# A change to a kernel

A Trainium2 kernel in Tile. Each change is traced through the code before it is run; then its result is given, and at the end why.

## The inputs

From the reference program:

~~~python
D_MODEL = 1024
BATCH = 1
SEQ = 512
DEPTH = 1
DEC_BATCH = 8
DEC_SEQ = 1
PAST_LEN = 1024
PAGE_SIZE = 128
N_HEADS = 8
HEAD_DIM = 64
D_ATTN = N_HEADS * HEAD_DIM
D_CONV = 512
CONV_W = 3
D_FF = -(-8 * D_MODEL // (3 * 256)) * 256
Q_BLOCK = 128
ALPHA = (2 * DEPTH) ** 0.25
BETA = (8 * DEPTH) ** -0.25
LN_EPS = 1e-5
SCALE = HEAD_DIM ** -0.5
OFF_Q = 0
OFF_K = OFF_Q + D_ATTN
OFF_V = OFF_K + D_ATTN
OFF_F = OFF_V + D_ATTN
OFF_H = OFF_F + N_HEADS
OFF_B = OFF_H + D_CONV
OFF_C = OFF_B + D_CONV
OFF_G = OFF_C + D_CONV
D_IN = OFF_G + 2 * D_MODEL
kernel_name = "fox_shortconv_gated_hybrid_step"
~~~

The reference program's inputs, by name, type and shape:

~~~text
x_prompt: float32 [1, 512, 1024]
x_sample: float32 [8, 1, 1024]
cache_k: float32 [1, 80, 128, 8, 64]
cache_v: float32 [1, 80, 128, 8, 64]
cache_logf: float32 [1, 80, 128, 8]
state_conv: float32 [1, 8, 2, 512]
page_table: int32 [8, 8]
w_in: float32 [1, 1024, 5128]
b_f: float32 [1, 8]
b_gate: float32 [1, 2048]
conv_w: float32 [1, 3, 512]
w_attn_proj: float32 [1, 512, 1024]
w_conv_proj: float32 [1, 512, 1024]
w_out: float32 [1, 1024, 1024]
ln1_g: float32 [1, 1024]
ln1_b: float32 [1, 1024]
w_gate_up: float32 [1, 1024, 5632]
w_down: float32 [1, 2816, 1024]
ln2_g: float32 [1, 1024]
ln2_b: float32 [1, 1024]
~~~

## The kernel

This version passes the check below.

~~~python
import heapq
import itertools
from contextlib import ExitStack
import numpy as np
import concourse.bass as bass
import concourse.tile as tile
from concourse import mybir
F32 = mybir.dt.float32
F32R = mybir.dt.float32r
I32 = mybir.dt.int32
AF = mybir.ActivationFunctionType
ALU = mybir.AluOpType
AX = mybir.AxisListType
P = 128
TP = 512
TS = 8
T = TP + TS
NA = T // 2
NH = 8
HD = 64
D = 1024
KD = D // P
DFF = 2816
KF = DFF // P
ALPHA = 2.0 ** 0.25
EPS = 1e-5
SCALE = HD ** -0.5
NPOOL = 80
ND = 4
NCH = HD // ND
NEG = -1.0e30
O0 = 512 - NA
BY_HAND = {mybir.EngineType.PE, mybir.EngineType.DVE, mybir.EngineType.Activation}
LAG = 1.2
STEP, LAG_T, LAG_V = 2.6, 5.0, 2.4
LAG_D, SLACK, RING = 9.0, 0.2, 6.4
NF1, NSP, NF2, NS2 = 2, 4, 5, 4
SEQ = "q0 f q1 k0 v0 q2 q3 k1 v1 c0 h0 k2 v2 b0 c1 h1 b1 k3 v3 c2 h2 b2 c3 h3 b3 g0 g1"
COUNT = itertools.count()
def r(ap):
    return ap.bitcast(F32)
class Vec:
    def __init__(self, s):
        self.s = s
    def __getattr__(self, name):
        f, s = getattr(self.s.nc.vector, name), self.s
        def call(out, *a, **k):
            n = 1
            for x in out.shape[1:]:
                n *= x
            rate = 6.4e-3 if name == "reciprocal" else 0.53e-3 if name == "tensor_scalar" else 1.05e-3
            s.dve = max(s.dve, s.pe) + 0.07 + n * rate
            return f(out, *a, **k)
        return call
class K:
    def __init__(self, tc, wpool, psum, plan):
        self.tc, self.nc, self.wpool, self.psum = tc, tc.nc, wpool, psum
        self.plan, self.raw, self.hl, self.kept = iter(plan), [], [], {}
        self.pe, self.dve, self.later, self.fill = 0.0, 0.0, [], []
        self.v, self.extra = Vec(self), 0.0
    def after(self, us, fn, *args, must=True):
        heapq.heappush(self.later, (self.pe + us, next(COUNT), must, fn, args))
    def chain(self, *steps, must=True):
        us = 0
        for dt, fn in steps:
            us += dt
            self.after(us, fn, must=must)
    def fire(self):
        _, _, _, fn, args = heapq.heappop(self.later)
        fn(*args)
    def run(self, us):
        end, self.extra = self.pe + us + self.extra, 0.0
        while self.later and self.later[0][0] <= end:
            self.pe = max(self.pe, self.later[0][0])
            self.fire()
        self.pe = max(self.pe, end)
        while self.fill and self.fill[0][0] <= self.pe and self.dve < self.pe + SLACK:
            self.fill.pop(0)[1]()
    def drain(self, every=False):
        while any(e[2] or every for e in self.later) or every and self.fill:
            if self.later and not (every and self.fill and self.fill[0][0] < self.later[0][0]):
                self.pe = max(self.pe, self.later[0][0])
                self.fire()
            else:
                self.fill.pop(0)[1]()
    def hi(self, hi, src):
        self.nc.scalar.copy(hi, src)
    def lo(self, lo, src, hi):
        self.v.tensor_tensor(lo, src, r(hi), ALU.subtract)
    def split(self, hi, lo, src, lag=LAG):
        self.hi(hi, src)
        self.after(lag, self.lo, lo, src, hi)
    def load(self):
        w = next(self.plan, None)
        if w is not None:
            n = w.shape[-1]
            t = self.wpool.tile([P, 1024], F32, tag="wr", bufs=3, name="wr")
            self.nc.sync.dma_start(t[:, :n], w)
            self.raw.append((t, n, w))
    def prepare(self):
        if not self.raw:
            return
        t, n, w = self.raw.pop(0)
        h, l = self.kept.get(id(w)) or [self.wpool.tile([P, 1024], F32R, tag=g, bufs=2, name=g) for g in ("wh", "wl")]
        cols = [slice(0, n // 2), slice(n // 2, n)]
        steps = [(self.hi, h[:, c], t[:, c]) for c in cols] + [(self.lo, l[:, c], t[:, c], h[:, c]) for c in cols]
        self.hl.append((h, l, w, steps))
    def weights(self, want, us):
        if not self.hl:
            self.prepare()
        h, l, w, steps = self.hl.pop(0)
        assert w is want
        while steps:
            self.step(steps)
        self.load()
        self.after(0.1 * us, self.next_split, us)
        return h, l
    def next_split(self, us):
        self.prepare()
        if self.hl:
            steps = self.hl[-1][3]
            for n in range(4):
                self.after(0.15 * us * n + (0.1 * us if n > 1 else 0), self.step, steps)
    def step(self, steps):
        if steps:
            fn, *args = steps.pop(0)
            fn(*args)
    def mm(self, outs, w, xh, xl, ks, off=0, start=True, stop=True):
        nc = self.nc
        wh, wl = w
        nk = len(ks)
        for n, k in enumerate(ks):
            c = off + n * P
            for p, (a, b) in enumerate(((wh, xh), (wh, xl), (wl, xh))):
                for ap, c0 in outs:
                    nc.tensor.matmul(ap, a[:, c:c + P], b[k][:, c0:c0 + ap.shape[-1]],
                                     start=start and n == 0 and p == 0, stop=stop and n == nk - 1 and p == 2)
            self.run(KT * len(outs))
    def ps_full(self):
        t = self.psum.tile([P, 1024], F32, tag="ps", bufs=2, name="ps")
        return t[:, O0:O0 + T], [(t[:, O0:512], 0), (t[:, 512:512 + T - NA], NA)]
    def ps_one(self):
        return self.psum.tile([P, 512], F32, tag="b1", bufs=4, name="b1")
KT = 0.333
class Norm:
    def __init__(self, s, c0, y, res, nf, pool, ones, gb, out):
        self.s, self.nc, self.c0, self.c = s, s.nc, c0, slice(c0, c0 + NA)
        self.y, self.res, self.nf, self.pool, self.ones, self.gb, self.out = y, res, nf, pool, ones, gb, out
    def t(self, name, bufs=2):
        return self.pool.tile([P, NA], F32, tag="ln" + name, bufs=bufs, name="ln" + name)
    def acc(self, m):
        nc, v, ym = self.nc, self.s.v, self.y[:, m, self.c]
        if m == 0:
            self.Q, self.E = self.t("Q"), ym
            nc.scalar.activation(self.Q, ym, AF.Square)
            return
        q = self.t("q")
        nc.scalar.activation(q, ym, AF.Square)
        if m == KD - 1:
            self.last = ym, q
            return
        self.s.after(LAG, v.tensor_tensor, self.Q, self.Q, q, ALU.add)
        e, self.E = self.E, self.t("E") if m == 1 else self.E
        v.tensor_tensor(self.E, e, ym, ALU.add)
    def add(self, m, ps):
        v, ym, nf = self.s.v, self.y[:, m, self.c], self.nf
        if m >= nf:
            v.tensor_tensor(ym, ym, ps, ALU.add)
            self.acc(m)
            return
        v.scalar_tensor_tensor(ym, self.res[:, m, self.c], ALPHA, ps, ALU.mult, ALU.add)
        if m == 0:
            self.S = ym
        else:
            p, self.S = self.S, self.t("S") if m == 1 else self.S
            v.tensor_tensor(self.S, p, ym, ALU.add)
    def shift(self):
        nc, nf = self.nc, self.nf
        sp = self.s.ps_one()[:, 0:NA]
        nc.tensor.matmul(sp, self.ones[:, 1, :], self.S, start=True, stop=True)
        self.sh = self.t("sh")
        nc.scalar.mul(self.sh, sp, 1.0 / (nf * P))
        for m in range(nf, KD):
            self.s.after(0.6 + 1.3 * (m - nf), self.ahead, m)
        self.s.after(0.9, self.first)
    def ahead(self, m):
        self.s.v.scalar_tensor_tensor(self.y[:, m, self.c], self.res[:, m, self.c], ALPHA, self.sh,
                                      ALU.mult, ALU.subtract)
    def first(self):
        for n in range(self.nf):
            y = self.y[:, n, self.c]
            self.s.v.tensor_tensor(y, y, self.sh, ALU.subtract)
            self.acc(n)
    def stats(self):
        nc = self.nc
        self.dl, self.v2 = self.s.ps_one()[:, 0:NA], self.s.ps_one()[:, 0:NA]
        for ap, parts in ((self.dl, (self.E, self.last[0])), (self.v2, (self.Q, self.last[1]))):
            for n, x in enumerate(parts):
                nc.tensor.matmul(ap, self.ones[:, 0, :], x, start=n == 0, stop=n == 1)
        self.var, self.rs, self.nd = self.t("var", 1), self.t("S"), self.t("sh")
        nc.scalar.activation(self.var, self.dl, AF.Square)
    def stats2(self):
        self.s.v.scalar_tensor_tensor(self.var, self.v2, EPS, self.var, ALU.add, ALU.subtract)
        self.nc.scalar.activation(self.var, self.var, AF.Sqrt)
    def stats3(self):
        self.s.v.reciprocal(self.rs, self.var)
        self.s.v.tensor_tensor(self.nd, self.dl, self.rs, ALU.mult)
    def finish(self, m, g=2):
        v = self.s.v
        rs, nd = (x.unsqueeze(1).to_broadcast([P, g, NA]) for x in (self.rs, self.nd))
        ym = self.y[:, m:m + g, self.c]
        v.tensor_tensor(ym, ym, rs, ALU.mult)
        v.tensor_tensor(ym, ym, nd, ALU.subtract)
        self.out(m, g, self.c, self.gb)
    def end(self, lag, step):
        self.s.chain((lag, self.stats), (0.5, self.stats2), (0.8, self.stats3))
        for n, m in enumerate(range(0, KD, 2)):
            self.s.after(lag + 1.4 + step * n, self.finish, m)
def build(ctx, tc, i, o):
    nc = tc.nc
    def W(n):
        return w_in[n]
    w_in = [i["w_in"][n] for n in range(40)]
    w_f = i["w_f"]
    w_pa, w_pc = ([i[n][m] for m in range(4)] for n in ("w_pa", "w_pc"))
    w_out = [i["w_out"][m] for m in range(KD)]
    w_gu = [i["w_gu"][m] for m in range(2 * KF)]
    cuts = ((0, 8), (8, 16), (16, 22))
    w_down = [[i["w_down"][m][:, a * P:b * P] for a, b in cuts] for m in range(KD)]
    Q, KK, V, HH, B, C, G = 0, 4, 8, 12, 16, 20, 24
    first = {"q": Q, "k": KK, "v": V, "h": HH, "b": B, "c": C, "g": G + KD}
    seq = [(n[0], int(n[1:] or 0)) for n in SEQ.split()]
    plan = [w_f if n == "f" else W(first[n] + j) for n, j in seq]
    early = sum(n == "g" for n, _ in seq)
    conv_out = []
    for m in range(early, KD):
        conv_out.append((m, [p for p in range(4) if 2 * p + 1 <= m and all(p not in c for _, c in conv_out)]))
        plan += [W(G + KD + m)] + [w_pc[p] for p in conv_out[-1][1]]
    plan += [W(G + m) for m in range(KD)] + w_pa + w_out
    plan += w_gu[:2 * NSP] + w_gu
    plan += [c for m in range(NF2) for c in w_down[m]]
    plan += [c for _ in range(2) for m in range(NF2, KD) for c in w_down[m]]
    const = ctx.enter_context(tc.tile_pool(name="const", bufs=1, side="left"))
    wpool = ctx.enter_context(tc.tile_pool(name="w", bufs=1, side="left"))
    psum = ctx.enter_context(tc.tile_pool(name="psum", bufs=1, space=bass.MemoryType.PSUM))
    dram = ctx.enter_context(tc.tile_pool(name="dram", bufs=1, space=bass.MemoryType.DRAM))
    s = K(tc, wpool, psum, plan)
    v = s.v
    full_us, half_us = 2 * KD * KT, KD * KT
    vec = const.tile([P, 64], F32, name="vec")
    ident = const.tile([P, P], F32, name="ident")
    ones = const.tile([P, 2, P], F32, name="ones")
    era1 = ExitStack()
    xp = era1.enter_context(tc.tile_pool(name="xp", bufs=1, side="right"))
    rawp = era1.enter_context(tc.tile_pool(name="rawp", bufs=1, side="right"))
    sgp = era1.enter_context(tc.tile_pool(name="sgp", bufs=1, side="right"))
    dec = era1.enter_context(tc.tile_pool(name="dec", bufs=1, side="right"))
    att_ctx = ExitStack()
    qp = att_ctx.enter_context(tc.tile_pool(name="qp", bufs=1, side="right"))
    xraw_ctx = ExitStack()
    xraw = xraw_ctx.enter_context(tc.tile_pool(name="xraw", bufs=1, side="right"))
    s.load()
    s.prepare()
    first_split = s.hl[0][3]
    s.step(first_split)
    xh, xl = [], []
    for k in range(KD):
        xr = xraw.tile([P, T], F32, name=f"xr{k}")
        nc.sync.dma_start(xr, i["xT"][:, k, :])
        h = xp.tile([P, T], F32R, name=f"xh{k}")
        l = xp.tile([P, T], F32R, name=f"xl{k}")
        s.hi(h, xr)
        if k == 0:
            s.step(first_split)
            s.step(first_split)
        s.lo(l, xr, h)
        if k == 1:
            s.step(first_split)
        xh.append(h)
        xl.append(l)
    s.load()
    s.dve = 0
    nc.gpsimd.dma_start(vec, i["vec"])
    nc.gpsimd.dma_start(ident, i["cst"][:, 0:P])
    cpad = P + TP
    nc.gpsimd.memset(ones[:, 0, :], 1.0 / D)
    nc.gpsimd.memset(ones[:, 1, :], 1.0)
    bg = vec[:, 0:16]
    cw = vec[:, 16:28]
    bf = vec[0:NH, 60:61]
    lng = vec[:, 28:60]
    def gb(n):
        return lambda m: [lng[:, (n + e) * KD + m:(n + e) * KD + m + 1] for e in range(2)]
    aT = rawp.tile([P, 4, T], F32, name="aT")
    cbT = rawp.tile([P, 4, T], F32, name="cbT")
    d_cst = dec.tile([P, 8], F32, name="d_cst")
    nc.gpsimd.dma_start(d_cst, i["cst"][:, cpad:cpad + 8])
    hcol, m0, mneg = d_cst[:, 0:1], d_cst[:, 1:2], d_cst[:, 2:3]
    pt = dec.tile([P, 4], I32, name="pt")
    nc.gpsimd.dma_start(pt, i["pt"])
    hc = dec.tile([P, NCH], I32, name="hc")
    nc.gpsimd.dma_start(hc, i["hc"])
    pts = dec.tile([P, 4], F32, name="pts")
    idx = dec.tile([P, 4, NCH], I32, name="idx")
    nc.gpsimd.tensor_scalar(pts, pt, float(NH * NCH), None, ALU.mult)
    for j in range(4):
        nc.gpsimd.tensor_scalar(idx[:, j, :], hc, pts[:, j:j + 1], None, ALU.add)
    lidx = dec.tile([P, 4], I32, name="lidx")
    nc.gpsimd.tensor_scalar(lidx, pt, 8.0, hcol, ALU.mult, ALU.add)
    lf = dec.tile([P, 512], F32, name="lf")
    for j in range(4):
        nc.gpsimd.indirect_dma_start(lf[:, j * P:(j + 1) * P], None, i["clf"],
                                     bass.IndirectOffsetOnAxis(lidx[:, j:j + 1], 0))
    def swap(src, name, n=1):
        t = dec.tile([P, n], F32, name=name)
        v.tensor_copy(t[0:64, :], src[64:128, :])
        v.tensor_copy(t[64:128, :], src[0:64, :])
        return t
    def expand(t, n, w):
        m = dram.tile([TS, NH * w], F32, name="m_" + t.name)
        nc.sync.dma_start(m, n)
        for half in range(2):
            nc.sync.dma_start(t[half * 64:half * 64 + 64, :], m.rearrange("b (h w) -> (b h) w", h=NH))
    def rows(t, src):
        ps = s.ps_one()
        for j in range(4):
            nc.tensor.transpose(ps[0:TS, j * P:(j + 1) * P], src[:, j, :], ident)
        n = dec.tile([TS, 512], F32, tag="nat", bufs=1, name="nat")
        v.tensor_copy(n, ps[0:TS, :])
        expand(t, n, HD)
    qd, kd, vd = (dec.tile([P, HD], F32, name=n) for n in ("qd", "kd", "vd"))
    qs, ks, vs = (dec.tile([P, 4, TS], F32, name=n) for n in ("qs", "ks", "vs"))
    lfn = dec.tile([P, 1], F32, name="lfn")
    logfs = dec.tile([NH, TS], F32, name="logfs")
    lfs = dec.tile([TS, NH], F32, name="lfs")
    qraw = qp.tile([P, 4, T], F32, name="qraw")
    xraw_ctx.close()
    att = att_ctx.enter_context(tc.tile_pool(name="att", bufs=1, side="right", reuse_waits="tile"))
    def proj(w):
        full, outs = s.ps_full()
        s.mm(outs, s.weights(w, full_us), xh, xl, range(KD))
        return full
    def query(j):
        nc.scalar.mul(qraw[:, j, :], proj(W(Q + j)), SCALE)
        s.after(LAG, v.tensor_copy, qs[:, j, :], qraw[:, j, TP:T])
    def forget(_):
        ps = proj(w_f)
        z, a, e, u, w1, w2 = (att.tile([NH, T], F32, tag=g, bufs=n, name="fz")
                              for g, n in (("sc", 4),) * 4 + (("cc", 1), ("cu", 1)))
        aux = [att.tile([NH, 2, TP], F32R, tag=g, bufs=2, name="aux") for g in ("pTh", "pTl", "pTh")]
        nc.gpsimd.memset(r(aux[1]), 1.0)
        nc.scalar.activation(z, ps[0:NH, :], AF.Identity, bias=bf)
        act = nc.scalar.activation
        logf, csum = a, e
        def one():
            v.scalar_tensor_tensor(a, z, -1.0, z, ALU.mult, ALU.max)
        def two():
            v.tensor_scalar(u, e, 1.0, None, ALU.add)
        def three():
            v.tensor_scalar(w2, u, -1.0, None, ALU.add)
            v.tensor_tensor(w2, e, w2, ALU.subtract)
        def four():
            v.tensor_tensor(w2, w2, u, ALU.mult)
            v.tensor_tensor(w1, w1, w2, ALU.add)
            v.scalar_tensor_tensor(logf, z, 0.0, w1, ALU.min, ALU.subtract)
            nc.sync.dma_start(o["logf"], logf)
            v.tensor_copy(logfs, logf[:, TP:T])
            v.tensor_tensor_scan(csum[:, 0:TP], ones[0:NH, 1, 0:1].to_broadcast([NH, TP]), logf[:, 0:TP], 0.0,
                                 ALU.mult, ALU.add)
            v.tensor_copy(aux[0][:, 0, :], csum[:, 0:TP])
        def five():
            v.tensor_tensor(aux[0][:, 1, :], csum[:, 0:TP], r(aux[0][:, 0, :]), ALU.subtract)
            v.tensor_scalar(aux[2], r(aux[0]), -1.0, None, ALU.mult)
            for n in range(3):
                nc.sync.dma_start(auxd[:, 2 * n:2 * n + 2, :], r(aux[n]))
        s.chain((1.0, one), (1.0, lambda: act(e, a, AF.Exp, scale=-1.0)), (1.0, two),
                (0.6, lambda: act(w1, u, AF.Ln)), (0.2, three),
                (0.8, lambda: act(u, w1, AF.Exp, scale=-1.0)), (1.0, four), (0.7, five), (4.0, forget_rows))
    auxd = dram.tile([NH, 6, TP], F32, name="auxd")
    def forget_rows():
        pz = s.ps_one()
        nc.tensor.transpose(pz[0:TS, 0:NH], logfs, ident[0:NH, 0:NH])
        v.tensor_copy(lfs, pz[0:TS, 0:NH])
        expand(lfn, lfs, 1)
    NB = 2
    Q2, QB, K2, KB = ([att.tile([P, 2, TP], F32R, name=f"{n}_{b}") for b in range(NB)] for n in ("Q2", "QB", "K2", "KB"))
    for b in range(NB):
        for t in (QB[b], KB[b]):
            nc.gpsimd.memset(r(t[0:64, 1, :]), 0.0)
    o2 = [(64, 0), (0, 1)]
    mask = att.tile([P, TP], F32, name="mask")
    nc.gpsimd.dma_start(mask, i["cst"][:, P:P + TP])
    V2 = att.tile([P, 4, NH, P], F32R, name="V2")
    def value(j):
        ps = proj(W(V + j))
        raw = att.tile([P, T], F32, tag="kvr", bufs=2, name="vraw")
        nc.scalar.copy(raw, ps)
        nc.sync.dma_start(o["vT"][:, j, :], raw)
        s.after(LAG, v.tensor_copy, vs[:, j, :], raw[:, TP:T])
        s.after(1.5, value_rows, j, raw)
    def value_rows(j, raw):
        tr = s.ps_one()
        for kb in range(4):
            nc.tensor.transpose(tr[:, kb * P:(kb + 1) * P], raw[:, kb * P:(kb + 1) * P], ident)
        s.extra += 0.24
        tv = tr.rearrange("p (k h d) -> p k h d", k=4, h=2)
        s.split(V2[:, :, 2 * j:2 * j + 2, 0:HD], V2[:, :, 2 * j:2 * j + 2, HD:P], tv)
    def key(j):
        b = j % NB
        ps = proj(W(KK + j))
        raw = att.tile([P, T], F32, tag="kvr", bufs=2, name="kraw")
        nc.scalar.copy(raw, ps)
        s.after(LAG, v.tensor_copy, ks[:, j, :], raw[:, TP:T])
        nc.sync.dma_start(o["kT"][:, j, :], raw)
        for hh in range(2):
            h = 2 * j + hh
            p0, sl = o2[hh]
            nc.sync.dma_start(r(QB[b][p0:p0 + 4, sl, :]), auxd[h, 0:4, :])
            nc.sync.dma_start(r(KB[b][p0:p0 + 4, sl, :]), auxd[h, 2:6, :])
            me = slice(hh * 64, hh * 64 + 64)
            ot = slice(64 - hh * 64, 128 - hh * 64)
            q, k = qraw[me, j, 0:TP], raw[me, 0:TP]
            at = 0.6 + 2.4 * hh
            s.after(at, s.split, Q2[b][me, hh, :], Q2[b][ot, hh, :], q)
            s.after(at + 0.6, s.split, K2[b][me, hh, :], KB[b][me, hh, :], k)
            s.after(at + 1.2, nc.scalar.copy, K2[b][ot, hh, :], k)
            s.after(at + 1.8, nc.scalar.copy, QB[b][me, hh, :], q)
    class Unit:
        def __init__(self, j, hh, g):
            self.j, self.hh, self.g, self.b = j, hh, g, j % NB
        def scores(self, e):
            b, hh, qb = self.b, self.hh, 2 * self.g + e
            if e == 0:
                self.h = att.tile([P, 4, 2 * P], F32R, tag="pTh", bufs=2, name="pTh")
                self.l = att.tile([P, 4, 2 * P], F32R, tag="pTl", bufs=2, name="pTl")
            kk = slice(0, 68) if hh == 0 else slice(0, P)
            n, q0 = (qb + 1) * P, qb * P
            sp = s.ps_one()
            nc.tensor.matmul(sp[:, :n], Q2[b][:, hh, q0:q0 + P], K2[b][:, hh, :n], start=True, stop=False)
            nc.tensor.matmul(sp[:, :n], QB[b][kk, hh, q0:q0 + P], KB[b][kk, hh, :n], start=False, stop=True)
            s.extra += n / 1200
            sc = att.tile([P, T], F32, tag="sc", bufs=4, name="sc")
            st = att.tile([P, 4], F32, tag="st", bufs=6, name="st")
            v.tensor_tensor_reduce(sc[:, :n], sp[:, :n], mask[:, TP - n:TP], -1.0, 3.0e38,
                                   ALU.add, ALU.min, st[:, 0:1])
            s.chain((0.4, lambda: nc.scalar.activation(sc[:, :n], sc[:, :n], AF.Exp, bias=st[:, 0:1], scale=-1.0,
                                                       accum_out=st[:, 1:2])),
                    (LAG, lambda: v.reciprocal(st[:, 2:3], st[:, 1:2])),
                    (0.1, lambda: nc.scalar.mul(sc[:, :n], sc[:, :n], st[:, 2:3])))
            s.after(LAG_T, self.turn, e, sc)
        def turn(self, e, sc):
            qb = 2 * self.g + e
            n = (qb + 1) * P
            tr = s.ps_one()
            for kb in range(qb + 1):
                nc.tensor.transpose(tr[:, kb * P:(kb + 1) * P], sc[:, kb * P:(kb + 1) * P], ident)
            s.extra += 0.06 * (qb + 1)
            tv = tr[:, :n].rearrange("p (k q) -> p k q", k=qb + 1)
            s.split(*(x[:, 0:qb + 1, e * P:(e + 1) * P] for x in (self.h, self.l)), tv)
            if e == 1:
                s.after(LAG_V, self.values)
        def values(self):
            j, hh, g = self.j, self.hh, self.g
            nk = 2 * g + 2
            pv = s.ps_one()
            for kb in range(nk):
                c0 = P if kb == nk - 1 else 0
                for n, pT in enumerate((self.h, self.l)):
                    nc.tensor.matmul(pv[:, c0:2 * P], V2[:, kb, 2 * j + hh, :], pT[:, kb, c0:],
                                     start=kb == 0 and n == 0, stop=kb == nk - 1 and n == 1)
            s.extra += 0.22 * nk
            tmp = att.tile([64, 2 * P], F32, tag="pvt", bufs=2, name="pvt")
            nc.scalar.copy(tmp, pv[64:128, 0:2 * P])
            s.after(0.8, v.tensor_tensor, aT[hh * 64:hh * 64 + 64, j, g * 2 * P:(g + 1) * 2 * P], pv[0:64, 0:2 * P],
                    tmp, ALU.add)
    free = [0.0]
    def attention(j):
        at = max(s.pe + 4.6, free[0])
        for n, (g, hh, e) in enumerate((g, hh, e) for g in range(2) for hh in range(2) for e in range(2)):
            if e == 0:
                u = Unit(j, hh, g)
            s.after(at - s.pe, u.scores, e)
            at += STEP
        free[0] = at
    cvo = rawp.tile([P, 4, 10], F32, name="cvo")
    stt = rawp.tile([P, 4, 2, TS], F32, name="stt")
    nc.gpsimd.dma_start(stt, i["st"])
    nc.sync.dma_start(o["cv1"], stt[:, :, 1, :])
    cc = {}
    def conv_c(j):
        c = att.tile([P, T], F32, tag="cc", bufs=1, name="cc")
        nc.scalar.copy(c, proj(W(C + j)))
        cc[j] = c
    def conv_h(j):
        w, c = cw[:, 3 * j:3 * j + 3], cc[j]
        ps = proj(W(HH + j))
        u = att.tile([P, T + 2], F32, tag="cu", bufs=1, name="cu")
        nc.gpsimd.memset(u[:, 0:2], 0.0)
        v.tensor_tensor(u[:, 2:], c, ps, ALU.mult)
        def taps():
            v.scalar_tensor_tensor(c[:, 0:TP], u[:, 1:TP + 1], w[:, 1:2], c[:, 0:TP], ALU.mult, ALU.add)
            v.tensor_scalar(c[:, TP:], stt[:, j, 0, :], w[:, 0:1], None, ALU.mult)
            v.scalar_tensor_tensor(c[:, TP:], stt[:, j, 1, :], w[:, 1:2], c[:, TP:], ALU.mult, ALU.add)
        def taps2():
            v.scalar_tensor_tensor(c[:, 0:TP], u[:, 2:TP + 2], w[:, 2:3], c[:, 0:TP], ALU.mult, ALU.add)
            v.scalar_tensor_tensor(c[:, TP:], u[:, TP + 2:], w[:, 2:3], c[:, TP:], ALU.mult, ALU.add)
            v.tensor_copy(cvo[:, j, :], u[:, TP:])
        s.chain((0.6, lambda: nc.scalar.mul(c[:, 0:TP], u[:, 0:TP], w[:, 0:1])), (LAG, taps), (0.7, taps2))
    def conv_b(j):
        v.tensor_tensor(cbT[:, j, :], cc[j], proj(W(B + j)), ALU.mult)
    acc = dec.tile([P, 516], F32, name="acc")
    av = acc[:, 0:512].rearrange("p (a k) -> p a k", a=4)
    jv = lf.rearrange("p (a k) -> p a k", a=4)
    oo = dec.tile([P, HD], F32, name="oo")
    ring = [0.0]
    def gather(c):
        src = i["ck"] if c < NCH else i["cvv"]
        t = dec.tile([P, 4, ND * P], F32, tag="kv", bufs=2, name="kv")
        for j in range(4):
            nc.gpsimd.indirect_dma_start(t[:, j, :], None, src,
                                         bass.IndirectOffsetOnAxis(idx[:, j, c % NCH:c % NCH + 1], 0))
        ring[0] = max(ring[0], s.pe) + RING
        for dd in range(ND):
            s.fill.append((ring[0] + 2.5, lambda dd=dd: work(c, dd, t)))
    def work(c, dd, t):
        d = c % NCH * ND + dd
        x = t[:, :, dd * P:(dd + 1) * P]
        if c >= NCH:
            v.tensor_tensor_reduce(jv, x, av, 1.0, 0.0, ALU.mult, ALU.add, oo[:, d:d + 1])
        elif d == 0:
            v.tensor_scalar(av, x, qd[:, 0:1], None, ALU.mult)
        else:
            v.scalar_tensor_tensor(av, x, qd[:, d:d + 1], av, ALU.mult, ALU.add)
        if dd == ND - 1:
            if c + 2 < 2 * NCH:
                gather(c + 2)
            if c == NCH - 1:
                decode_softmax()
            elif c == 2 * NCH - 1:
                decode_end()
    def decode_softmax():
        hold, s.fill = s.fill, []
        cs = lf
        v.tensor_tensor_scan(cs, ones[:, 1, 0:1].to_broadcast([P, 512]), lf, 0.0, ALU.mult, ALU.add)
        tsw = swap(cs[:, 511:512], "tsw")
        sm = dec.tile([P, 8], F32, name="sm")
        v.scalar_tensor_tensor(sm[:, 0:1], tsw, m0, cs[:, 511:512], ALU.mult, ALU.add)
        v.tensor_tensor(sm[:, 0:1], sm[:, 0:1], lfn, ALU.add)
        v.scalar_tensor_tensor(acc[:, 0:512], acc[:, 0:512], sm[:, 0:1], cs, ALU.add, ALU.subtract)
        def one():
            v.tensor_tensor_reduce(cs[:, 0:HD], qd, kd, 1.0, 0.0, ALU.mult, ALU.add, sm[:, 1:2])
            v.tensor_tensor(acc[:, 512:513], sm[:, 1:2], mneg, ALU.add)
            v.tensor_reduce(sm[:, 2:3], acc[:, 0:513], AX.X, ALU.max)
            xsw = swap(sm[:, 2:3], "xsw")
            v.tensor_tensor(sm[:, 3:4], sm[:, 2:3], xsw, ALU.max)
            v.tensor_scalar(sm[:, 3:4], sm[:, 3:4], -1.0, None, ALU.mult)
        def two():
            nc.scalar.activation(acc[:, 0:513], acc[:, 0:513], AF.Exp, bias=sm[:, 3:4], accum_out=sm[:, 4:5])
        def three():
            ssw = swap(sm[:, 4:5], "ssw")
            v.tensor_tensor(sm[:, 5:6], sm[:, 4:5], ssw, ALU.add)
            v.reciprocal(sm[:, 6:7], sm[:, 5:6])
            v.tensor_scalar(acc[:, 0:513], acc[:, 0:513], sm[:, 6:7], None, ALU.mult)
            s.fill += hold
        s.chain((1.2, one), (1.5, two), (1.8, three), must=False)
    def decode_end():
        v.scalar_tensor_tensor(oo, vd, acc[:, 512:513], oo, ALU.mult, ALU.add)
        ot = dec.tile([64, HD], F32, name="ot")
        v.tensor_copy(ot, oo[64:128, :])
        v.tensor_tensor(ot, ot, oo[0:64, :], ALU.add)
        s.after(1.0, decode_turn, ot, must=False)
    def decode_turn(ot):
        pz = s.ps_one()
        nc.tensor.transpose(pz[0:64, 0:64], ot, ident[0:64, 0:64])
        pv = pz[0:64, 0:64].rearrange("d (b j e) -> d j e b", b=TS, e=2)
        for hh in range(2):
            v.tensor_copy(aT[hh * 64:hh * 64 + 64, :, TP:T], pv[:, :, hh, :])
        for j in range(4):
            s.after(LAG + 0.7 * j, lambda j=j: s.split(ah[j], al[j], aT[:, j, :]), must=False)
    sgc = []
    def gate_early(m):
        sg = sgp.tile([P, T], F32, name=f"sge{m}")
        nc.scalar.activation(sg, proj(W(G + KD + m)), AF.Identity, bias=bg[:, KD + m:KD + m + 1])
        sgc.append(sg)
    done = set()
    for n, j in seq:
        {"q": query, "f": forget, "k": key, "v": value, "c": conv_c, "h": conv_h, "b": conv_b, "g": gate_early}[n](j)
        done.add((n, j))
        if n in "kv" and {("k", j), ("v", j)} <= done:
            attention(j)
        for name, t, x in (("q", qd, qs), ("k", kd, ks), ("v", vd, vs)):
            if n == name and all((n, m) in done for m in range(4)):
                s.after(3.3, rows, t, x)
        if n == "q" and all((n, m) in done for m in range(4)):
            s.after(1.0, gather, 0)
            s.after(1.0 + RING, gather, 1)
    s.drain()
    nc.sync.dma_start(o["cvu"], cvo)
    att_ctx.close()
    mp_ctx = ExitStack()
    mp = mp_ctx.enter_context(tc.tile_pool(name="mp", bufs=1, side="left", reuse_waits="tile"))
    hl = era1.enter_context(tc.tile_pool(name="hl", bufs=1, side="right", reuse_waits="tile"))
    mh = [mp.tile([P, T], F32R, name=f"mh{n}") for n in range(KD)]
    ml = [mp.tile([P, T], F32R, name=f"ml{n}") for n in range(KD)]
    mcp = era1.enter_context(tc.tile_pool(name="mcp", bufs=1, side="left", reuse_waits="tile"))
    mc = sgc + [mcp.tile([P, T], F32, name=f"mc{n}") for n in range(early, KD)]
    def hilo(nm):
        h = [hl.tile([P, T], F32R, name=f"{nm}h{n}") for n in range(4)]
        l = [hl.tile([P, T], F32R, name=f"{nm}l{n}") for n in range(4)]
        return h, l
    def gate(c):
        sg = hl.tile([P, T], F32, tag="sg", bufs=8, name="sg")
        nc.scalar.activation(sg, proj(W(G + c)), AF.Sigmoid, bias=bg[:, c:c + 1])
        return sg
    def branch(m, w, h, l):
        full, outs = s.ps_full()
        s.mm(outs, w, h, l, range(4), off=(m % 2) * 512)
        return full
    cbh, cbl = hilo("cb")
    ah, al = hilo("a")
    for j in range(4):
        s.after(0.8 * j, s.split, cbh[j], cbl[j], cbT[:, j, :])
    for m in range(early):
        s.after(4.0 + m, nc.scalar.activation, sgc[m], sgc[m], AF.Sigmoid)
    for m, pairs in conv_out:
        sgc.append(gate(KD + m))
        for p in pairs:
            w2 = s.weights(w_pc[p], full_us)
            for n in (2 * p, 2 * p + 1):
                v.tensor_tensor(mc[n], sgc[n], branch(n, w2, cbh, cbl), ALU.mult)
    sga = [gate(m) for m in range(KD)]
    s.drain(True)
    for m in range(KD):
        if m % 2 == 0:
            w2 = s.weights(w_pa[m // 2], full_us)
        v.tensor_tensor(sga[m], sga[m], branch(m, w2, ah, al), ALU.mult)
        v.tensor_tensor(mc[m], sga[m], mc[m], ALU.add)
        s.split(mh[m], ml[m], mc[m], 1.0)
    s.drain()
    era1.close()
    x1p = ctx.enter_context(tc.tile_pool(name="x1p", bufs=1, side="right", reuse_waits="tile"))
    x1 = x1p.tile([P, KD, T], F32, name="x1")
    x1h = x1p.tile([P, KD, T], F32R, name="x1h")
    x1l = x1p.tile([P, KD, T], F32R, name="x1l")
    halves = (0, NA)
    def tiles(x):
        return [x[:, k, :] for k in range(x.shape[1])]
    n1_ctx = ExitStack()
    n1 = n1_ctx.enter_context(tc.tile_pool(name="n1", bufs=1, side="left", reuse_waits="tile"))
    y = n1.tile([P, KD, T], F32, name="y")
    nc.sync.dma_start(y, i["xT"])
    def out1(m, g, c, gb):
        for k in range(m, m + g):
            gg, bb = gb(k)
            nc.scalar.activation(x1[:, k, c], y[:, k, c], AF.Identity, bias=bb, scale=gg)
        s.split(x1h[:, m:m + g, c], x1l[:, m:m + g, c], x1[:, m:m + g, c], 2.2)
    for m in range(NF1, KD):
        s.kept[id(w_out[m])] = [n1.tile([P, 1024], F32R, name=f"wo{z}{m}") for z in range(2)]
    la, lb = norms = [Norm(s, c0, y, y, NF1, n1, ones, gb(0), out1) for c0 in halves]
    for m in range(NF1):
        full, outs = s.ps_full()
        s.mm(outs, s.weights(w_out[m], full_us), mh, ml, range(KD))
        for n in norms:
            n.add(m, full[:, n.c])
    s.after(1.2, la.shift)
    s.after(3.4, lb.shift)
    for n in norms:
        for m in range(NF1, KD):
            if n is la:
                s.weights(w_out[m], half_us)
            ps = s.ps_one()[:, 0:NA]
            s.mm([(ps, n.c0)], s.kept[id(w_out[m])], mh, ml, range(KD))
            n.add(m, ps)
        n.end(1.7, 2.0)
    fe = ctx.enter_context(tc.tile_pool(name="fe", bufs=1, side="right", reuse_waits="tile"))
    x1hk, x1lk = tiles(x1h), tiles(x1l)
    fh, fl = [], []
    def ftiles(pool, n):
        fh.append(pool.tile([P, T], F32R, name=f"fh{n}"))
        fl.append(pool.tile([P, T], F32R, name=f"fl{n}"))
    def swiglu(n, c0, nn, half):
        sg = fe.tile([P, T], F32, tag="sl", bufs=2, name="sl")
        for g in range(2):
            if half:
                ps = s.ps_one()[:, 0:nn]
                outs = [(ps, c0)]
            else:
                ps, outs = s.ps_full()
            s.mm(outs, s.weights(w_gu[2 * n + g], half_us if half else full_us), x1hk, x1lk, range(KD))
            if g == 0:
                nc.scalar.activation(sg[:, 0:nn], ps, AF.Silu)
            else:
                v.tensor_tensor(sg[:, 0:nn], sg[:, 0:nn], ps, ALU.mult)
                s.split(fh[n][:, c0:c0 + nn], fl[n][:, c0:c0 + nn], sg[:, 0:nn])
    for n in range(NSP):
        ftiles(fe, n)
    for n in range(NSP):
        swiglu(n, 0, NA, True)
    s.drain()
    n1_ctx.close()
    mp_ctx.close()
    fp_ = ctx.enter_context(tc.tile_pool(name="fp", bufs=1, side="right", reuse_waits="tile"))
    for n in range(NSP):
        swiglu(n, NA, NA, True)
    for n in range(NSP, KF):
        ftiles(fp_, n)
        swiglu(n, 0, T, False)
    def down(m, outs):
        for q, (k0, k1) in enumerate(cuts):
            us = (k1 - k0) * KT * len(outs)
            s.mm(outs, s.weights(w_down[m][q], us), fh, fl, range(k0, k1), start=q == 0, stop=q == 2)
    n2 = ctx.enter_context(tc.tile_pool(name="n2", bufs=1, side="left", reuse_waits="tile"))
    y2 = n2.tile([P, KD, T], F32, name="y2")
    def out2(m, g, c, gb):
        for k in range(m, m + g):
            gg, bb = gb(k)
            t = y2[:, k, c]
            if k % 2:
                nc.scalar.activation(t, t, AF.Identity, bias=bb, scale=gg)
            else:
                v.tensor_scalar(t, t, gg, bb, ALU.mult, ALU.add)
        nc.sync.dma_start(o["yT"][:, m:m + g, c], y2[:, m:m + g, c])
    la, lb = norms = [Norm(s, c0, y2, x1, NS2, n2, ones, gb(2), out2) for c0 in halves]
    for m in range(NF2):
        full, outs = s.ps_full()
        down(m, outs)
        for n in norms:
            n.add(m, full[:, n.c])
        if m == NS2 - 1:
            s.after(2.0, la.shift)
            s.after(5.2, lb.shift)
    for n in norms:
        for m in range(NF2, KD):
            ps = s.ps_one()[:, 0:NA]
            down(m, [(ps, n.c0)])
            n.add(m, ps)
        n.end(1.7 if n is la else 0, 4.0)
    s.drain()
def kernel(x_prompt, x_sample, cache_k, cache_v, cache_logf, state_conv, page_table,
           w_in, b_f, b_gate, conv_w, w_attn_proj, w_conv_proj, w_out,
           ln1_g, ln1_b, w_gate_up, w_down, ln2_g, ln2_b):
    import concourse.bacc as bacc
    from concourse.bass_utils import run_bass_kernel_spmd
    def c(a):
        return np.ascontiguousarray(a)
    def wt(w, kt):
        n = w.shape[1] // P
        return c(w.reshape(kt, P, n, P).transpose(2, 1, 0, 3).reshape(n, P, kt * P))
    def fm(v):
        return v.reshape(-1, P).T
    x = np.concatenate([np.asarray(x_prompt)[0], np.asarray(x_sample)[:, 0]], axis=0)
    wi = np.asarray(w_in)[0]
    wg = np.asarray(w_gate_up)[0]
    a = {}
    a["xT"] = c(x.T.reshape(KD, P, T).transpose(1, 0, 2))
    a["w_in"] = wt(np.concatenate([wi[:, :1536], wi[:, 1544:]], axis=1), KD)
    a["w_f"] = wt(np.concatenate([wi[:, 1536:1544], np.zeros((D, P - NH), np.float32)], axis=1), KD)[0]
    a["w_pa"] = c(wt(np.asarray(w_attn_proj)[0], 4).reshape(4, 2, P, 512).transpose(0, 2, 1, 3).reshape(4, P, 1024))
    a["w_pc"] = c(wt(np.asarray(w_conv_proj)[0], 4).reshape(4, 2, P, 512).transpose(0, 2, 1, 3).reshape(4, P, 1024))
    a["w_out"] = wt(np.asarray(w_out)[0], KD)
    gu = wt(wg, KD)
    a["w_gu"] = c(np.stack([gu[:KF], gu[KF:]], axis=1).reshape(2 * KF, P, 1024))
    a["w_down"] = wt(np.asarray(w_down)[0], KF)
    vec = np.zeros((P, 64), np.float32)
    vec[:, 0:16] = fm(np.asarray(b_gate)[0])
    vec[:, 16:28] = np.asarray(conv_w)[0].reshape(3, 4, P).transpose(2, 1, 0).reshape(P, 12)
    for n, v in enumerate((ln1_g, ln1_b, ln2_g, ln2_b)):
        vec[:, 28 + 8 * n:36 + 8 * n] = fm(np.asarray(v)[0])
    vec[0:NH, 60] = np.asarray(b_f)[0]
    a["vec"] = vec
    a["st"] = c(np.asarray(state_conv)[0].transpose(2, 1, 0).reshape(4, P, 2, TS).transpose(1, 0, 2, 3))
    a["ck"] = c(np.asarray(cache_k)[0].transpose(0, 2, 3, 1).reshape(NPOOL * NH * HD // ND, ND * P))
    a["cvv"] = c(np.asarray(cache_v)[0].transpose(0, 2, 3, 1).reshape(NPOOL * NH * HD // ND, ND * P))
    a["clf"] = c(np.asarray(cache_logf)[0].transpose(0, 2, 1).reshape(NPOOL * NH, P))
    ptab = np.asarray(page_table).reshape(TS, 2, 4).transpose(1, 0, 2)
    a["pt"] = c(np.broadcast_to(ptab[:, :, None, :], (2, TS, NH, 4)).reshape(P, 4))
    hh = np.arange(P) % NH
    a["hc"] = c((hh[:, None] * NCH + np.arange(NCH)[None, :]).astype(np.int32))
    cst = np.zeros((P, P + TP + 8), np.float32)
    cst[:, 0:P] = np.eye(P)
    cst[:, P + 384:P + 512] = np.where(np.arange(P)[None, :] <= np.arange(P)[:, None], 0.0, NEG)
    cst[:, P + TP] = hh
    cst[0:64, P + TP + 1] = 1.0
    cst[0:64, P + TP + 2] = NEG
    a["cst"] = cst
    outs = {"yT": (P, KD, T), "kT": (P, 4, T), "vT": (P, 4, T), "logf": (NH, T), "cvu": (P, 4, 10), "cv1": (P, 4, TS)}
    nc = bacc.Bacc("TRN2", target_bir_lowering=False, num_devices=1)
    ia = {n: nc.dram_tensor(f"in_{n}", v.shape, mybir.dt.from_np(v.dtype), kind="ExternalInput").ap() for n, v in a.items()}
    oa = {n: nc.dram_tensor(f"out_{n}", v, F32, kind="ExternalOutput").ap() for n, v in outs.items()}
    with tile.TileContext(nc) as tc, tc.manual_schedule(engines=BY_HAND), ExitStack() as ctx:
        build(ctx, tc, ia, oa)
    res = run_bass_kernel_spmd(nc, [{f"in_{n}": v for n, v in a.items()}], core_ids=[0]).results[0]
    g = {n: np.asarray(res[f"out_{n}"]) for n in outs}
    y = g["yT"].transpose(2, 1, 0).reshape(T, D)
    kk, vv = (g[n].transpose(2, 1, 0).reshape(T, NH, HD) for n in ("kT", "vT"))
    lf = g["logf"].T
    cu = g["cvu"].transpose(2, 1, 0).reshape(10, 512)
    c1 = g["cv1"].transpose(2, 1, 0).reshape(TS, 512)
    return (c(y[None, :TP]), c(y[TP:, None]),
            c(kk[None, None, :TP]), c(vv[None, None, :TP]), c(lf[None, None, :TP]), c(cu[None, None, 0:2]),
            c(kk[None, TP:, None]), c(vv[None, TP:, None]), c(lf[None, TP:, None]),
            c(np.stack([c1, cu[2:]], axis=1)[None]))
~~~

## The check

Each version is built for the chip and then run in the instruction-level simulator with its race detector on. The run must end, and the outputs must be finite and agree with the reference within bounds. A version can fail by a data race, a semaphore race, a deadlock, NaN or inf, wrong values, a read of memory that it has not written, or a refusal by the build. The simulator fills memory that was never written with NaN and refuses most reads of bytes that still belong to an earlier tile. Tile gives a tile its slot at its first write; tiles of one tag take their slots in the order in which the code first writes them, while other ready work may be reordered; a deadlock over slots is found when the kernel is built.

## Change 1, to the kernel above

~~~diff
--- before.py
+++ after.py
@@ -31,10 +31,12 @@
 NEG = -1.0e30
 O0 = 512 - NA
 BY_HAND = {mybir.EngineType.PE, mybir.EngineType.DVE, mybir.EngineType.Activation}
+LAG_D = 3.5
 LAG = 1.2
-STEP, LAG_T, LAG_V = 2.6, 5.0, 2.4
-LAG_D, SLACK, RING = 9.0, 0.2, 6.4
+STEP, LAG_T, LAG_V = 2.8, 6.0, 3.6
+LAG_X, LAG_S, SLACK, RING = 2.5, 2.4, 0.4, 4.4
 NF1, NSP, NF2, NS2 = 2, 4, 5, 4
+SPLIT_AT = 0.0, 0.1, 0.25, 0.4
 SEQ = "q0 f q1 k0 v0 q2 q3 k1 v1 c0 h0 k2 v2 b0 c1 h1 b1 k3 v3 c2 h2 b2 c3 h3 b3 g0 g1"
 COUNT = itertools.count()
 def r(ap):
@@ -83,6 +85,11 @@
                 self.fire()
             else:
                 self.fill.pop(0)[1]()
+    def spare(self, us, fn, *args):
+        self.fill.append((self.pe + us, lambda: fn(*args)))
+    def flush(self, until=lambda: False):
+        while self.fill and not until():
+            self.fill.pop(0)[1]()
     def hi(self, hi, src):
         self.nc.scalar.copy(hi, src)
     def lo(self, lo, src, hi):
@@ -113,14 +120,14 @@
         while steps:
             self.step(steps)
         self.load()
-        self.after(0.1 * us, self.next_split, us)
+        self.after(0.05 * us, self.next_split, us)
         return h, l
     def next_split(self, us):
         self.prepare()
         if self.hl:
             steps = self.hl[-1][3]
-            for n in range(4):
-                self.after(0.15 * us * n + (0.1 * us if n > 1 else 0), self.step, steps)
+            for at in SPLIT_AT:
+                self.after(at * us, self.step, steps)
     def step(self, steps):
         if steps:
             fn, *args = steps.pop(0)
@@ -149,22 +156,23 @@
     def t(self, name, bufs=2):
         return self.pool.tile([P, NA], F32, tag="ln" + name, bufs=bufs, name="ln" + name)
     def acc(self, m):
-        nc, v, ym = self.nc, self.s.v, self.y[:, m, self.c]
+        nc, s, ym = self.nc, self.s, self.y[:, m, self.c]
         if m == 0:
             self.Q, self.E = self.t("Q"), ym
             nc.scalar.activation(self.Q, ym, AF.Square)
             return
-        q = self.t("q")
+        q = self.t("q", 4)
         nc.scalar.activation(q, ym, AF.Square)
         if m == KD - 1:
             self.last = ym, q
             return
-        self.s.after(LAG, v.tensor_tensor, self.Q, self.Q, q, ALU.add)
         e, self.E = self.E, self.t("E") if m == 1 else self.E
-        v.tensor_tensor(self.E, e, ym, ALU.add)
+        s.spare(0, s.v.tensor_tensor, self.E, e, ym, ALU.add)
+        s.spare(LAG, s.v.tensor_tensor, self.Q, self.Q, q, ALU.add)
     def add(self, m, ps):
         v, ym, nf = self.s.v, self.y[:, m, self.c], self.nf
         if m >= nf:
+            self.s.flush(lambda: self.ready > m)
             v.tensor_tensor(ym, ym, ps, ALU.add)
             self.acc(m)
             return
@@ -174,29 +182,31 @@
         else:
             p, self.S = self.S, self.t("S") if m == 1 else self.S
             v.tensor_tensor(self.S, p, ym, ALU.add)
-    def shift(self):
+    def shift(self, order):
         nc, nf = self.nc, self.nf
         sp = self.s.ps_one()[:, 0:NA]
         nc.tensor.matmul(sp, self.ones[:, 1, :], self.S, start=True, stop=True)
+        self.s.extra += 0.43
         self.sh = self.t("sh")
         nc.scalar.mul(self.sh, sp, 1.0 / (nf * P))
-        for m in range(nf, KD):
-            self.s.after(0.6 + 1.3 * (m - nf), self.ahead, m)
-        self.s.after(0.9, self.first)
+        self.ready = nf
+        for m in order:
+            self.s.spare(1.0, self.first if m < nf else self.ahead, m)
     def ahead(self, m):
         self.s.v.scalar_tensor_tensor(self.y[:, m, self.c], self.res[:, m, self.c], ALPHA, self.sh,
                                       ALU.mult, ALU.subtract)
-    def first(self):
-        for n in range(self.nf):
-            y = self.y[:, n, self.c]
-            self.s.v.tensor_tensor(y, y, self.sh, ALU.subtract)
-            self.acc(n)
+        self.ready = m + 1
+    def first(self, m):
+        y = self.y[:, m, self.c]
+        self.s.v.tensor_tensor(y, y, self.sh, ALU.subtract)
+        self.acc(m)
     def stats(self):
         nc = self.nc
         self.dl, self.v2 = self.s.ps_one()[:, 0:NA], self.s.ps_one()[:, 0:NA]
         for ap, parts in ((self.dl, (self.E, self.last[0])), (self.v2, (self.Q, self.last[1]))):
             for n, x in enumerate(parts):
                 nc.tensor.matmul(ap, self.ones[:, 0, :], x, start=n == 0, stop=n == 1)
+        self.s.extra += 1.74
         self.var, self.rs, self.nd = self.t("var", 1), self.t("S"), self.t("sh")
         nc.scalar.activation(self.var, self.dl, AF.Square)
     def stats2(self):
@@ -213,9 +223,14 @@
         v.tensor_tensor(ym, ym, nd, ALU.subtract)
         self.out(m, g, self.c, self.gb)
     def end(self, lag, step):
-        self.s.chain((lag, self.stats), (0.5, self.stats2), (0.8, self.stats3))
+        s = self.s
+        s.after(lag - 0.1, s.flush)
+        s.chain((lag, self.stats), (LAG_S, self.stats2), (0.9, self.stats3))
         for n, m in enumerate(range(0, KD, 2)):
-            self.s.after(lag + 1.4 + step * n, self.finish, m)
+            if step:
+                s.after(lag + LAG_S + 1.0 + step * n, self.finish, m)
+            else:
+                s.after(lag + LAG_S + 1.0, s.spare, 0, self.finish, m)
 def build(ctx, tc, i, o):
     nc = tc.nc
     def W(n):
@@ -397,7 +412,7 @@
         nc.scalar.copy(raw, ps)
         nc.sync.dma_start(o["vT"][:, j, :], raw)
         s.after(LAG, v.tensor_copy, vs[:, j, :], raw[:, TP:T])
-        s.after(1.5, value_rows, j, raw)
+        s.after(3.0, value_rows, j, raw)
     def value_rows(j, raw):
         tr = s.ps_one()
         for kb in range(4):
@@ -521,7 +536,7 @@
                                          bass.IndirectOffsetOnAxis(idx[:, j, c % NCH:c % NCH + 1], 0))
         ring[0] = max(ring[0], s.pe) + RING
         for dd in range(ND):
-            s.fill.append((ring[0] + 2.5, lambda dd=dd: work(c, dd, t)))
+            s.fill.append((ring[0] + LAG_D, lambda dd=dd: work(c, dd, t)))
     def work(c, dd, t):
         d = c % NCH * ND + dd
         x = t[:, :, dd * P:(dd + 1) * P]
@@ -562,7 +577,7 @@
             v.reciprocal(sm[:, 6:7], sm[:, 5:6])
             v.tensor_scalar(acc[:, 0:513], acc[:, 0:513], sm[:, 6:7], None, ALU.mult)
             s.fill += hold
-        s.chain((1.2, one), (1.5, two), (1.8, three), must=False)
+        s.chain((1.2, one), (LAG_X, two), (2.0, three), must=False)
     def decode_end():
         v.scalar_tensor_tensor(oo, vd, acc[:, 512:513], oo, ALU.mult, ALU.add)
         ot = dec.tile([64, HD], F32, name="ot")
@@ -647,23 +662,25 @@
         return [x[:, k, :] for k in range(x.shape[1])]
     n1_ctx = ExitStack()
     n1 = n1_ctx.enter_context(tc.tile_pool(name="n1", bufs=1, side="left", reuse_waits="tile"))
-    y = n1.tile([P, KD, T], F32, name="y")
-    nc.sync.dma_start(y, i["xT"])
+    with tc.high_priority(150):
+        for n in range(0, KD, 2):
+            nc.sync.dma_start(x1[:, n:n + 2, :], i["xT"][:, n:n + 2, :])
     def out1(m, g, c, gb):
         for k in range(m, m + g):
             gg, bb = gb(k)
-            nc.scalar.activation(x1[:, k, c], y[:, k, c], AF.Identity, bias=bb, scale=gg)
+            nc.scalar.activation(x1[:, k, c], x1[:, k, c], AF.Identity, bias=bb, scale=gg)
         s.split(x1h[:, m:m + g, c], x1l[:, m:m + g, c], x1[:, m:m + g, c], 2.2)
     for m in range(NF1, KD):
         s.kept[id(w_out[m])] = [n1.tile([P, 1024], F32R, name=f"wo{z}{m}") for z in range(2)]
-    la, lb = norms = [Norm(s, c0, y, y, NF1, n1, ones, gb(0), out1) for c0 in halves]
+    la, lb = norms = [Norm(s, c0, x1, x1, NF1, n1, ones, gb(0), out1) for c0 in halves]
     for m in range(NF1):
         full, outs = s.ps_full()
         s.mm(outs, s.weights(w_out[m], full_us), mh, ml, range(KD))
         for n in norms:
             n.add(m, full[:, n.c])
-    s.after(1.2, la.shift)
-    s.after(3.4, lb.shift)
+    order = [NF1, 0, *range(1, NF1), *range(NF1 + 1, KD)]
+    s.after(1.2, la.shift, order)
+    s.after(3.4, lb.shift, order)
     for n in norms:
         for m in range(NF1, KD):
             if n is la:
@@ -671,7 +688,7 @@
             ps = s.ps_one()[:, 0:NA]
             s.mm([(ps, n.c0)], s.kept[id(w_out[m])], mh, ml, range(KD))
             n.add(m, ps)
-        n.end(1.7, 2.0)
+        n.end(1.7, 2.0 if n is la else 0)
     fe = ctx.enter_context(tc.tile_pool(name="fe", bufs=1, side="right", reuse_waits="tile"))
     x1hk, x1lk = tiles(x1h), tiles(x1l)
     fh, fl = [], []
@@ -696,7 +713,7 @@
         ftiles(fe, n)
     for n in range(NSP):
         swiglu(n, 0, NA, True)
-    s.drain()
+    s.drain(True)
     n1_ctx.close()
     mp_ctx.close()
     fp_ = ctx.enter_context(tc.tile_pool(name="fp", bufs=1, side="right", reuse_waits="tile"))
@@ -727,15 +744,15 @@
         for n in norms:
             n.add(m, full[:, n.c])
         if m == NS2 - 1:
-            s.after(2.0, la.shift)
-            s.after(5.2, lb.shift)
+            s.after(2.0, la.shift, range(KD))
+            s.after(3.0, lb.shift, range(KD))
     for n in norms:
         for m in range(NF2, KD):
             ps = s.ps_one()[:, 0:NA]
             down(m, [(ps, n.c0)])
             n.add(m, ps)
         n.end(1.7 if n is la else 0, 4.0)
-    s.drain()
+    s.drain(True)
 def kernel(x_prompt, x_sample, cache_k, cache_v, cache_logf, state_conv, page_table,
            w_in, b_f, b_gate, conv_w, w_attn_proj, w_conv_proj, w_out,
            ln1_g, ln1_b, w_gate_up, w_down, ln2_g, ln2_b):
~~~

### Trace

1. The diff in order.
- Constants: `LAG_D` becomes 3.5. `STEP`, `LAG_T`, `LAG_V`, `SLACK`, `RING` move, and `LAG_X`, `LAG_S`, `SPLIT_AT` are new.
- `spare`/`flush`: new access to the FIFO list `s.fill`.
- `weights`/`next_split`: weight splits (tags `wh`, `wl`) are placed at other times.
- `Norm.acc`: tag `lnq` goes from 2 to 4 slots, and the E and Q sums go through `spare`.
- `Norm.add`: flushes until `ready > m`. `shift` now queues `ahead` and `first` as single fill entries.
- `stats`/`end`: extra PE time, a flush before `stats`, other lags.
- `value_rows`, gather and decode softmax: lags only.
- Norm 1 works in place on `x1`, loaded by four DMAs. Tile `y` is gone.
- `drain(True)` twice, and new shift arguments.

2. In-place `x1`. The DMAs cover k = 0..7 of `x1` under that name. `add` for m < 2 reads and writes the same slice; `ahead` does so for m >= 2. `out1` overwrites `x1` by an elementwise ACTIVATE with the same access pattern, then splits it. Norm 2 reads the result as residual. Every byte has a writer first. No new operand breaks an engine rule.

3. Does `acc(2)` meet an unset `self.E`? `flush(lambda: self.ready > m)` may stop after `ahead(2)`, so the counter clock must be run. Let time 0 be the end of the matmuls for m = 1. The four vector ops on 260 columns cost 0.343 each, so `dve` = 1.372. The half-weight steps come at 0.133, 0.399 (hi) and 0.799, 1.199 (lo, 0.608 each), so `dve` = 2.587. `la.shift` fires at 1.2, adds 0.43, and its fill entries carry 2.2. Runs end at 1.332, 2.095, 2.428, 2.761, 3.094. With `SLACK` 0.4: `ahead(2)` at 2.428, `first(0)` at 2.761, `first(1)` at 3.094. Only then comes `add(2)`. The attribute exists; this closes.

4. Are four `lnq` slots enough? Each `acc(m)`, m >= 1, writes a new q at once (`activation(q, ym, AF.Square)`), while its reader `Q += q` waits in the FIFO. After `add(2)`, q1 and q2 live; the list is a3..a7, E1, Q1, E2, Q2 and `dve` = 3.959.

5. m = 3. `lb.shift` fires at 3.4 and appends a2', f0', f1', a3'..a7' (primes for lb). Runs end at 3.427, 4.190, ... 6.188. The los come at 3.893 and 4.293. Fired: a3 at 4.190, a4 at 5.189, a5, a6, a7 by 6.188. `add(3)` makes `dve` 7.232, writes q3 and appends E3, Q3 behind the eight lb entries. Live: q1, q2, q3.

6. m = 4, from 6.188 to 8.852. E1 at 6.854, two los bring `dve` to 8.790, Q1 at 8.519, E2 at 8.852. `add(4)` makes it 9.819 and writes q4. Live: q2, q3, q4.

7. m = 5, to 11.516. Q2 at 9.518, two los to 11.377, a2' at 11.183, f0' at 11.516. `add(5)` writes q5, `dve` = 12.406. Live: q3, q4, q5. The list is f1', a3'..a7', E3, Q3, E4, Q4, E5, Q5.

8. m = 6, to 14.180. f1' at 12.182 calls lb's `acc(1)`, which takes the fourth slot (q1'). Two los bring `dve` to 13.964; a3' at 13.847, a4' at 14.180. `add(6)` finds `la.ready` already 8, so no flush runs. It then emits Square into q6. Live before it: q3, q4, q5, q1', all four slots. The list still begins a5', a6', a7', E3, Q3. So q6 needs q3's slot, whose reader is five fill entries away.

9. Is that merely a delay? Next is m = 7. `weights(w_out[7])` schedules the split of the following plan item, first `w_gu`. On ACT, after Square(q6), come its two `hi` copies at about 14.313 and 14.579. On DVE the two `lo` ops come at 14.979 and 15.379, each reading the `hi` result. `dve` is 14.993 after `add(6)`. At 14.846 only a5' fires (15.336); then the los take it to 16.55. Within m = 7 at most one or two more entries fit near 16.2 and later, all after the los. Q3 is thus emitted behind both los.

10. Orders of the hand-scheduled engines (`BY_HAND` holds PE, DVE and Activation):
- ACT: Square(q6), hi, hi, ...
- DVE: add(6), a5', lo (needs hi), lo, ..., E3, Q3.
Square(q6) waits for q3's release, that is for Q3 on DVE. Q3 is behind lo, lo waits for hi, and hi is behind Square(q6). The Trainium skill (PSUM page) gives ScalarE and VectorE queues as strict FIFO, so neither engine can pass its head. The cycle is closed. Can another slot free earlier? Q4, Q5 and Q1' all stand after Q3 or are not emitted yet: E1' and Q1' were appended at f1', behind Q5. None precedes the los.

11. Does clock rounding matter? Q3 stands five entries back when q6 is written and the los come after one of them; the nearest comparison (a3 at 4.190, 4.567 against 4.590) moves at most one entry. The finding stands with a small shift.

12. Other places. E captured at `acc` is consistent, since the FIFO keeps E1 before E2. The flush at `lag - 0.1` precedes `stats`. `drain(True)` empties the list before `n1_ctx.close()`. The old version read q after `LAG` from the heap, ahead of any backlog, with two slots; that bound is gone.

13. Weighing: the cycle over `lnq` at la's `add(6)` in norm 1 is fixed by emission order and so arises on every schedule that keeps the three engines' order. It should be met at build as a slot deadlock, before any value is computed. No race or unwritten read was found ahead of it. The remaining doubt is the exactness of the hand clock.

Verdict before the run: it deadlocks (chance of passing: 12 in 100).

### Result

The version deadlocked.

~~~text
DeadlockException: Deadlock detected!
Tile lnq_4997 (needed by I-4998, InstActivation from kernel.py::165) is waiting for a slot of tag 'lnq' (without tag= or offset=, a tile's tag is its name) of pool 'n1' (bufs=4); all of that tag's slots are held by lnq_4881, lnq_4918, lnq_4957, lnq_4971.
Tile wr_5323 (needed by I-5324, InstDMACopy from kernel.py::105) is waiting for a slot of tag 'wr' (without tag= or offset=, a tile's tag is its name) of pool 'w' (bufs=3); all of that tag's slots are held by wr_4959, wr_4999, wr_5275.
If the tiles on a line above must be live at the same time, raise bufs= for their tag or give some of them another tag.
  line 807, in kernel: with tile.TileContext(nc) as tc, tc.manual_schedule(engines=BY_HAND), ExitStack() as ctx:
~~~

## Trying a fix

Steps 8 to 10 already found it: `lnq_4997` is the q6 whose Square (I-4998) finds the four `lnq` slots of pool `n1` held, and `wr_5323` is the weight load stalled behind. The `spare` call in `acc` queues each reader without a bound, so slots must cover every q awaiting its sum.

~~~diff
--- before.py
+++ after.py
@@ -162,5 +162,5 @@
             nc.scalar.activation(self.Q, ym, AF.Square)
             return
-        q = self.t("q", 4)
+        q = self.t("q", 8)
         nc.scalar.activation(q, ym, AF.Square)
         if m == KD - 1:
~~~

In norm 1 at most q1 to q7 of `la` and q1 of `lb` can be live before the flush, so eight slots cover it. Norm 2 drains its list during the long `down` calls. The four slots add about 4.2 KB per partition: `n1` has the room of the dropped `y`, and the `n2` phase comes to about 210.7 KB of 213.0 KB. The narrow space there and a fault hidden behind the deadlock are the risks. Chance of passing: 82 in 100.

The patched version passed the check.

The run confirms that eight `lnq` slots end the deadlock, and that no second fault stops the simulated program; it was not run on a chip. The patch cures the fault and gives up only SBUF space. "queues each reader" is false of q7: the matmul in `stats` reads it. Norm 2 could need eleven slots, so its cover rests on the clock. A bound on the number of unread q tiles could remove that dependence.

## Why change 1 failed

Where all slots of a tag are held, the tag's next writer may stand in a hand-ordered queue only if the last reader of at least one of those slots does not depend on work behind that writer. ScalarE and VectorE are strict FIFO (the Trainium skill, PSUM page), so neither can pass its head. Before the change, `self.s.after(LAG, ...)` put `Q += q` in the heap, which fires by time whatever the DVE backlog; two slots were then enough.

On a chip. The build stops while the instructions are being ordered, so no program exists and nothing reaches a chip.

The trace in hindsight. The forecast before the first run was right, by the true cause. Steps 8 to 10 decided it; the recount gives the same live tiles and list.

Step 4 is false of q7: `acc` returns at `m == KD - 1` before the `spare` calls, so its reader never enters the FIFO. The deadlock comes before q7 is written.

Step 9 is false in "at most one or two more entries fit": three do, a6' at 16.178, a7' at 16.511 and E3 at 16.844 (17.238 against 17.244). Q3 still follows both `lo` operations.

Step 11 is false in "the nearest comparison (a3 at 4.190, 4.567 against 4.590)": that margin is 0.023, while E1 has 0.022, a7' 0.016 and E3 0.006.

The result settles the doubt about the hand clock as far as tag, pool and four holders go. Which q each printed name stands for remains a replay. The patched version's pass agrees with the cause, since it changes only the number of `lnq` slots.

To carry over. When the reader of a rotating tile moves into a deferred FIFO shared with other work while its writer is still emitted at once, count live tiles at each new write. Where they fill the slots, check that the reader which frees the slot does not itself depend on work behind that write, and that in its own in-order queue it stands before any operation that does.
